# A change to a kernel

A Trainium2 kernel in raw Bass. Each change is traced through the code before it is run; then its result is given, and at the end why.

## The inputs

From the reference program:

~~~python
D_MODEL = 1024
BATCH = 1
SEQ = 256
DEPTH = 1
GDN_HEADS = 8
GDN_DK = 128
GDN_DV = 128
GDN_CONV = 4
CHUNK = 64
SC_WIDTH = D_MODEL
SC_CONV = 3
D_FF_RAW = (8 * D_MODEL + 2) // 3
D_FF = (D_FF_RAW + 255) // 256 * 256
EPS = 1e-6
N_MOD = 6
QK_W = GDN_HEADS * GDN_DK
V_W = GDN_HEADS * GDN_DV
QKV_W = 2 * QK_W + V_W
Q_OFF = 0
K_OFF = Q_OFF + QK_W
V_OFF = K_OFF + QK_W
Z_OFF = V_OFF + V_W
A_OFF = Z_OFF + V_W
BETA_OFF = A_OFF + GDN_HEADS
SCB_OFF = BETA_OFF + GDN_HEADS
SCC_OFF = SCB_OFF + SC_WIDTH
SCX_OFF = SCC_OFF + SC_WIDTH
GA_OFF = SCX_OFF + SC_WIDTH
GB_OFF = GA_OFF + D_MODEL
IN_COLS = GB_OFF + D_MODEL
N_HEADS = 16
HEAD_DIM = D_MODEL // N_HEADS
D_FF_2 = ((8 * D_MODEL // 3 + 255) // 256) * 256
CONV_WIDTH = 3
N_MIXERS = 2
MOBA_BLOCK = 256
MOBA_TOPK = 3
MOBA_QCHUNK = 32
SB_QBLOCK = 128
REL_BUCKETS = 32
REL_MAX_DIST = 128
NORM_EPS = 1e-6
NEG = -1e30
_drawn_inputs = setup_inputs
def setup_inputs(seed=0):
    out = dict(first_inputs(seed))
    for name, value in second_inputs(seed + 1).items():
        if name != "x":
            out[name + "_2"] = value
    return out
def setup_inputs(seed=0):
    import zlib
    import numpy as np
    out = dict(_drawn_inputs(seed))
    spreads = {}
    factors = {'norm1_w': 6.663,
     'gdn_a_log': 2.777,
     'gdn_norm_w': 8.0,
     'norm2_w': 8.0,
     'normf_w': 2.704,
     'attn_norm_2': 6.297,
     'ffn_norm_2': 4.148,
     'conv_b_2': 4.265,
     'final_norm_2': 2.905}
    for name, (base, spread) in spreads.items():
        noise = np.random.default_rng([zlib.crc32(name.encode()), seed]).standard_normal(out[name].shape)
        drawn = base * np.exp(spread * noise) if base else spread * noise
        out[name] = jnp.asarray(drawn.astype(out[name].dtype))
    for name, factor in factors.items():
        out[name] = (out[name] * factor).astype(out[name].dtype)
    return out
~~~

## The kernel

This version passes the check below. Parts that the changes do not touch are left out, as marked.

~~~python
from contextlib import ExitStack
import numpy as np
import concourse.bass as bass
from concourse import mybir
F32 = mybir.dt.float32
F32R = mybir.dt.float32r
ALU = mybir.AluOpType
ACT = mybir.ActivationFunctionType
T = 256
NEG = -1e30
BANKS = 8
RAW = 3
# ... lines 13 to 15 left out
STREAMS = 3
WARM = 9
LEVELS = [1, 2, 4, 8, 16, 32]
VEC = {}
_at = 0
for _name, _n in (("c", 8), ("b_ada", 48), ("b_ada_f", 16), ("norm1", 8), ("gdn_conv", 96), ("gdn_norm", 1),
                  ("sc_conv", 24), ("norm2", 8), ("normf", 8), ("attn_norm", 8), ("ffn_norm", 8),
                  ("conv2", 132), ("conv2_b", 44), ("final", 8), ("a_log", 1), ("dt", 1), ("rel", 16)):
    VEC[_name] = _at
    _at += _n
# ... lines 26 to 32 stand in the diff
EARLY = CST["cmask"]
def constants():
    c = np.zeros((128, NCST), np.float32)
# ... lines 36 to 45 stand in the diff
    return c
def distances():
    c = np.zeros((32, 768), np.float32)
    d = 255 - np.arange(384)
    n = np.maximum(d, 1).astype(np.float32)
    large = 16 + (np.log(n / np.float32(16)) / np.float32(np.log(8.0)) * np.float32(16)).astype(np.int32)
    bucket = np.where(d < 16, np.maximum(d, 0), np.minimum(large, 31))
    for e in range(384):
# ... lines 54 to 68 left out
    def up(self, *event):
        self.count += self.step
        self.at[event] = self.count
        return self.sem, self.step
    def wait_ge(self, eng, *event):
        if Signal.counting:
            return
        n = self.at[event]
        if self.known.get(id(eng), 0) < n:
            self.known[id(eng)] = n
            eng.wait_ge(self.sem, n)
class Counting:
    def then_inc(self, sem, step):
        return self
# ... lines 83 to 86 left out
    def matmul(self, out, weights, moving, start=True, stop=True, skip_group_check=True):
        return self
    def transpose(self, out, in_, eye):
        return self
    def activation(self, out, in_, fn, bias=None, scale=None, accum_out=None):
        return self
    def memset(self, out, value):
        return self
# ... lines 95 to 100 left out
    def tensor_tensor(self, out, in0, in1, op):
        return self
    def tensor_scalar(self, out, in0, s0, s1, op0, op1=None):
        return self
    def scalar_tensor_tensor(self, out, in0, scalar, in1, op0, op1):
        return self
# ... lines 107 to 120 left out
MM = dict(stop=True, skip_group_check=True)
# ... lines 122 to 124 left out
def _program(nc, a, out, ctx):
    def sb(name, shape, dt=F32, where=ctx):
        return where.enter_context(nc.sbuf_tensor(name, shape, dt))
# ... lines 128 to 135 left out
    p_mm, p_misc, p_gdn, p_att, p_norm = (signal("pe_" + n) for n in ("mm", "misc", "gdn", "att", "norm"))
    a_hi, a_ev, a_misc, a_gdn, a_att, a_norm = (signal("act_" + n) for n in ("hi", "ev", "misc", "gdn", "att", "norm"))
    v_lo, v_ev, v_misc, v_gdn, v_att, v_norm = (signal("dve_" + n) for n in ("lo", "ev", "misc", "gdn", "att", "norm"))
    g_gdn, g_norm = (signal("pool_" + n) for n in ("gdn", "norm"))
    psum = [ctx.enter_context(nc.psum_tensor(f"ps{i}", [128, 512], F32)) for i in range(BANKS)]
# ... lines 141 to 146 left out
    cst = sb("cst", [128, NCST])
# ... lines 148 to 155 left out
    mixer = ExitStack()
    QT = sb("QT", [128, 8, T], where=mixer)
    KT = sb("KT", [128, 8, T], where=mixer)
    GA = KT
    V = sb("V", [128, 8, 2, 128], where=mixer)
    ZS = sb("ZS", [128, 8, T], where=mixer)
    M = sb("M", [128, 8, T], where=mixer)
    YH = sb("YH", [128, 8, T], F32R, where=mixer)
    YL = sb("YL", [128, 8, T], F32R, where=mixer)
    G40 = sb("G40", [64, T], where=mixer)
    GH = sb("GH", [8, T], F32R, where=mixer)
    GL = sb("GL", [8, T], F32R, where=mixer)
    eyeR = sb("eyeR", [8, 8], F32R, where=mixer)
    onesR = sb("onesR", [128, 128], F32R, where=mixer)
    GC = sb("GC", [128, 2, 40], where=mixer)
    ngc = sb("ngc", [128, 2, 8], where=mixer)
    neg = sb("neg", [128, 2, 8], where=mixer)
    kdc = sb("kdc", [128, 8], where=mixer)
# ... lines 174 to 184 stand in the diff
    RB = sb("RB", [16, 384], where=phase)
    DC = sb("DC", [32, 768], where=phase)
    ffn = ExitStack()
    FH = sb("FH", [128, 22, T], F32R, where=ffn)
    FL = sb("FL", [128, 22, T], F32R, where=ffn)
    ffn.close()
    QA = sb("QA", [128, 8, T], where=phase)
# ... lines 192 to 195 left out
    heads = [dict(p=sb(f"ap{i}", [128, 384], where=phase), pt=sb(f"apt{i}", [128, 3, 128], where=phase),
                  st=sb(f"ast{i}", [128, 8], where=phase), bank=psum[4 + i]) for i in range(4)]
# ... lines 198 to 203 left out
        return vec[:, VEC[name] + i:VEC[name] + i + n]
    def flat(t, j):
        return t[:, 2 * j:2 * j + 2, :].rearrange("p a b -> p (a b)")
    def pair(buf):
        return buf[:, :].rearrange("p (a b) -> p a b", a=2)
    eye = cst[:, CST["eye"]:CST["eye"] + 128]
    ones = cst[:, CST["ones"]:CST["ones"] + 128]
# ... lines 211 to 217 stand in the diff
    items, units, products = [], [], []
    def item(src, n, **kw):
        items.append(dict(src=src, n=n, i=len(items), units=[], **kw))
        return items[-1]
    def ada_item(b, kp, rows=False):
        item(a["ada"][b, :, 2048 * kp:2048 * (kp + 1)], 2048, ada=(b, kp), rows=rows)
    def unit(it, p, c, n, kn, width, k0):
        u = len(units)
        units.append(dict(u=u, item=it, c=c, n=n, kn=kn, width=width, p=p, k0=k0, at=len(p["units"])))
        it["units"].append(u)
        p["units"].append(u)
    def product(kind, j, src, x, width=256, split=False, parts=((0, 2048),)):
# ... lines 230 to 232 left out
        k0 = 0
        for at, n in parts:
            it = item(src[:, at:at + n], n, ada=None, rows=False)
            p["items"].append(it["i"])
            for c in range(0, n, 1024):
                m = min(1024, n - c)
                unit(it, p, c, m, m // width, width, k0)
                k0 += m // width
# ... lines 241 to 356 left out
        slot, before = yield from take(acc)
        emit("turn", b, 0, slot, bank, before)
        misc.give(bank, a_misc, "row", b)
        bank, before = yield from take(misc)
# ... lines 361 to 368 left out
        bank, before = yield from take(misc)
# ... lines 370 to 381 left out
        s, before = yield from take(sq)
# ... lines 383 to 388 left out
        s, before = sq.take()
        bank, bfree = misc.take()
# ... lines 391 to 399 left out
        bank, before = misc.take()
# ... lines 401 to 408 left out
        m, before = tmp.take()
# ... lines 410 to 421 left out
        kind, j, bank = p["kind"], p["j"], p["banks"][0]
        m, before = (yield from take(tmp)) if kind == "v" else (None, None)
# ... lines 424 to 436 left out
        (s0, f0), (s1, f1) = sq.take(), sq.take()
        emit("silu", j, 0, m, s0, f0, s1, f1)
        yield
        bank, before = yield from take(misc)
# ... lines 441 to 462 left out
        bank, before = yield from take(misc)
# ... lines 464 to 516 left out
        m, before = yield from take(tmp)
# ... lines 518 to 579 left out
        elif kind in ("z", "gb", "ga"):
# ... lines 581 to 617 left out
        elif kind in ("q2", "k2", "v2"):
# ... lines 619 to 623 left out
        elif kind in ("ug", "uv"):
# ... lines 625 to 671 left out
    def operands_of(p, unit):
        src, k0, kn = p["x"][2], unit["k0"], unit["kn"]
# ... lines 674 to 740 left out
        elif src in ("yb", "m", "f", "f2"):
# ... lines 742 to 750 left out
        elif src in ("yb", "m", "f", "f2"):
# ... lines 752 to 791 left out
    def sync_engine(e):
        e.dma_start(vec[:, :], a["vec"]).then_inc(*d_vec.up("vec"))
        for it in items:
# ... lines 795 to 798 left out
            if i == named["fg", 4]["items"][0]:
                v_misc.wait_ge(e, "rb")
                e.dma_start(bass.AP(a["scratch"].tensor, 0, [[384, 16], [6144, 32], [1, 384]]),
                            RB[:, None, :].broadcast_to([16, 32, 384])).then_inc(*d_rb.up("rb"))
# ... lines 803 to 810 left out
            if i == 0:
                e.dma_start(cst[:, 0:EARLY], a["cst"][:, 0:EARLY]).then_inc(*d_cst.up("cst"))
            if i == 1:
                e.dma_start(X[:, :, :].rearrange("p a b -> p (a b)"), a["xt"]).then_inc(*d_x.up("x"))
            if i == named["ab", 0]["items"][0]:
                e.dma_start(cst[:, EARLY:NCST], a["cst"][:, EARLY:NCST]).then_inc(*d_masks.up("masks"))
# ... lines 817 to 824 left out
    def pe_product(e, u, t):
        un = units[u]
        p, k0, kn, width = un["p"], un["k0"], un["kn"], un["width"]
# ... lines 828 to 843 left out
        for k in range(kn):
# ... lines 845 to 847 left out
            else:
                ins = e.matmul(o, wh[:, k, 128 * t:128 * t + 128], x_lo[:, k0 + k, :], start=False, **MM)
        ins.then_inc(*p_mm.up(u, t))
    def pe_gdn(e, h, k, st):
        S, j = streams[st], h // 2
        bank, xz = S["bank"], S["xz"]
        if k == 0:
# ... lines 855 to 857 left out
            if before_head[h] is not None:
                a_gdn.wait_ge(e, "ln", before_head[h])
            e.matmul(bank[:, 0:T], one_hot, GH[:, :], start=True, **MM)
            e.matmul(bank[:, 0:T], one_hot, GL[:, :], start=False, **MM)
            v_misc.wait_ge(e, "l2", j, 1)
            e.transpose(bank[:, 256:384], KT[:, h, c0], eye).then_inc(*p_gdn.up(h, 0))
        elif k == 1:
            a_gdn.wait_ge(e, "eg", h)
            for c in range(2):
                e.matmul(bank[:, cs[c]], KT[:, h, cs[c]], KT[:, h, cs[c]], start=True, **MM)
            for c in range(2):
                ins = e.matmul(bank[:, 256 + 128 * c:384 + 128 * c], KT[:, h, cs[c]], QT[:, h, cs[c]], start=True, **MM)
            ins.then_inc(*p_gdn.up(h, 1))
# ... lines 871 to 877 stand in the diff
            if n == 1:
                a_gdn.wait_ge(e, "x", h)
            else:
# ... lines 881 to 927 stand in the diff
            e.matmul(bank[:, 0:T], onesR[:, :], S["sl"][:, :], start=False, **MM).then_inc(*p_gdn.up(h, k))
    def pe_attend(e, h, k, st):
        A, j, ht, rows = heads[st], h // 4, h // 2, slice(64 * (h % 2), 64 * (h % 2) + 64)
        bank = A["bank"]
        if k == 0:
            a_ev.wait_ge(e, "plain", named["q2", j]["p"])
            a_ev.wait_ge(e, "plain", named["k2", j]["p"])
            if before_attend[h] is not None:
                v_att.wait_ge(e, "lo", before_attend[h])
            v_misc.wait_ge(e, "rb")
            e.matmul(bank[:, 0:128], QA[rows, ht, 0:128], KA[rows, ht, 0:128], start=True, **MM)
            e.matmul(bank[:, 128:384], QA[rows, ht, 128:256], KA[rows, ht, 0:256], start=True, **MM).then_inc(
                *p_att.up("qk", h))
        elif k == 4:
            v_att.wait_ge(e, "p", h)
            for n in range(3):
                ins = e.transpose(bank[:, 128 * n:128 * n + 128], A["p"][:, 128 * n:128 * n + 128], eye)
            ins.then_inc(*p_att.up("turn", h))
        elif k == 5:
# ... lines 947 to 949 left out
            e.matmul(bank[rows, 0:256], VA[:, 0, vs], A["pt"][:, 0:2, :].rearrange("p a b -> p (a b)"), start=True, **MM)
            e.matmul(bank[rows, 128:256], VA[:, 1, vs], A["pt"][:, 2, :], start=False, **MM).then_inc(*p_att.up("av", h))
# ... lines 952 to 956 left out
    def tensor_engine(e):
        for ev in plan:
# ... lines 959 to 976 left out
            elif kind == "turn" and ev[2] == 1:
# ... lines 978 to 980 left out
                d_cst.wait_ge(e, "cst")
# ... lines 982 to 992 left out
            elif kind == "norm_sq":
                _, n, j, s, _, b, before = ev
                free(e, before)
                d_cst.wait_ge(e, "cst")
# ... lines 997 to 1001 left out
                e.matmul(psum[b][:, 0:T], ones, sqs[s][:, T:2 * T], start=False, **MM).then_inc(*p_norm.up("sq", n, j))
            elif kind == "norm_r" and ev[1] == N3:
                warm(e, N3, *ev[3:])
            elif kind == "close":
# ... lines 1006 to 1008 left out
                e.matmul(psum[b][:, 0:T], ones, sqs[s0][:, 0:T], start=True, **MM).then_inc(*p_norm.up("part", n))
# ... lines 1010 to 1012 left out
                e.matmul(psum[b][:, 0:T], ones, sqs[s][:, T:2 * T], start=False, **MM).then_inc(*p_norm.up("sum", n))
                warm(e, n, b2, before2)
            elif kind == "decays" and ev[1] == 3:
# ... lines 1016 to 1018 left out
                a_misc.wait_ge(e, "beta")
                for c in range(2):
                    e.transpose(psum[b][:, 64 * c:64 * c + 40], G40[0:40, cs[c]], eye[0:40, 0:40])
                e.matmul(psum[b][:, 128:136], G40[0:8, 127:128].to_broadcast([8, 128]), eye[0:8, 0:8], start=True,
                         **MM).then_inc(*p_misc.up("G"))
# ... lines 1024 to 1030 left out
            elif kind == "l2sum":
# ... lines 1032 to 1034 left out
                e.matmul(psum[b][:, :], ones, sqs[s][:, :], start=True, **MM).then_inc(*p_misc.up("l2sum", j, n))
            elif kind == "bias":
# ... lines 1037 to 1039 left out
                e.matmul(psum[b][0:16, 0:384], vec[0:32, VEC["rel"]:VEC["rel"] + 16], DC[:, 0:384], start=True,
                         **MM).then_inc(*p_misc.up("bias"))
# ... lines 1042 to 1047 left out
    def act_evacuate(e, p, m, before):
        kind, j, n = p["kind"], p["j"], p["p"]
        bank = psum[p["banks"][0]]
# ... lines 1051 to 1053 left out
        elif kind == "gb":
            v_misc.wait_ge(e, "GL")
            ins = e.activation(flat(M, j), bank[:, :], ACT.Copy)
        elif kind == "ga":
            p_gdn.wait_ge(e, 2 * j, 17)
            p_gdn.wait_ge(e, 2 * j + 1, 17)
            ins = e.activation(flat(GA, j), bank[:, :], ACT.Copy)
        elif kind == "scc":
            free(e, before)
            ins = e.activation(tmps[m][:, :], bank[:, :], ACT.Copy)
# ... lines 1064 to 1067 left out
        elif kind == "q2":
            ins = e.activation(flat(QA, j), bank[:, :], ACT.Copy, scale=0.125)
        elif kind == "k2":
            ins = e.activation(flat(KA, j), bank[:, :], ACT.Copy, scale=1.0)
        else:
            ins = e.activation(VA[:, :, 256 * j:256 * j + 256], pair(bank), ACT.Copy)
        ins.then_inc(*a_ev.up("plain", n))
    def act_gdn(e, h, k, st):
        S, b = streams[st], streams[st]["bank"]
        if k == 1:
            v_gdn.wait_ge(e, "k0", h)
# ... lines 1079 to 1097 stand in the diff
            e.activation(S["dec"][:, :, :], pair(b[:, 0:T]), ACT.Square).then_inc(*a_gdn.up("sq", h))
            a_gdn.wait_ge(e, "sq", h)
            e.activation(pair(S["sh"]), S["dec"][:, :, :], ACT.Copy).then_inc(*a_gdn.up("sh", h))
        elif k == 21:
            p_gdn.wait_ge(e, h, 20)
            g_gdn.wait_ge(e, "sl", h)
            ln_exp(e)
            e.activation(S["dec"][:, :, :], pair(b[:, 0:T]), ACT.Ln, scale=1.0 / 128, bias=eps).then_inc(
                *a_gdn.up("ln", h))
            a_gdn.wait_ge(e, "ln", h)
            e.activation(S["dec"][:, :, :], S["dec"][:, :, :], ACT.Exp, scale=-0.5).then_inc(*a_gdn.up("r", h))
    def act_attend(e, h, k, st):
        A, ht, rows = heads[st], h // 2, slice(64 * (h % 2), 64 * (h % 2) + 64)
        P, st8, b = A["p"], A["st"], A["bank"]
        if k == 2:
            v_att.wait_ge(e, "neg", h)
# ... lines 1114 to 1118 left out
        elif k == 4:
            p_att.wait_ge(e, "turn", h)
            e.activation(A["pt"][:, :, :].rearrange("p a b -> p (a b)"), b[:, 0:384], ACT.Copy).then_inc(
                *a_att.up("pt", h))
        elif k == 6:
            p_att.wait_ge(e, "av", h)
            e.activation(OH[rows, ht, :], b[rows, 0:256], ACT.Copy).then_inc(*a_att.up("hi", h))
    def act_parts(e, n, j, m):
        for i in range(2):
# ... lines 1128 to 1135 left out
            if shift is None:
                e.activation(dst, src, ACT.Copy).then_inc(*a_norm.up("hi", n, kt))
            elif i:
                e.activation(src, src, ACT.Identity, bias=shift).then_inc(*a_norm.up("shifted", n, kt))
                a_norm.wait_ge(e, "shifted", n, kt)
                e.activation(dst, src, ACT.Copy).then_inc(*a_norm.up("hi", n, kt))
            else:
                e.activation(dst, src, ACT.Identity, bias=shift).then_inc(*a_norm.up("hi", n, kt))
    def act_ln_exp(e, n, b):
        ln_exp(e)
        e.activation(R[:, :], psum[b][:, 0:T], ACT.Ln, scale=1.0 / 1024, bias=eps).then_inc(*a_norm.up("ln", n))
        a_norm.wait_ge(e, "ln", n)
        e.activation(R[:, :], R[:, :], ACT.Exp, scale=-0.5).then_inc(*a_norm.up("r", n))
    def scalar_engine(e):
        loaded[0] = None
        for ev in plan:
            kind = ev[0]
            if kind == "hi":
# ... lines 1154 to 1159 left out
                e.activation(whl[u % HALF][0][:, 0:n], raw[i % RAW][:, c:c + n], ACT.Copy).then_inc(*a_hi.up(u))
# ... lines 1161 to 1237 left out
            elif kind == "silu":
                _, j, _, m, s0, f0, s1, f1 = ev
# ... lines 1240 to 1263 left out
            elif kind == "decays":
                k = ev[1]
                if k == 0:
# ... lines 1267 to 1270 left out
                    e.activation(G40[32:40, :], psum[p["banks"][0]][32:40, 0:T], ACT.Sigmoid).then_inc(
                        *a_misc.up("beta"))
                elif k == 1:
# ... lines 1274 to 1281 left out
                    e.activation(dt_abs, dt_abs, ACT.Ln, bias=ones[0:8, 0:1]).then_inc(*a_misc.up("softplus"))
                elif k == 2:
                    v_misc.wait_ge(e, "G40")
                    e.activation(GH[:, :], G40[0:8, :], ACT.Copy).then_inc(*a_misc.up("GH"))
                    e.activation(eyeR[:, :], eye[0:8, 0:8], ACT.Copy).then_inc(*a_misc.up("eyeR"))
                    e.activation(onesR[:, :], ones, ACT.Copy).then_inc(*a_misc.up("onesR"))
                elif k == 4:
                    v_misc.wait_ge(e, "kdc")
                    e.activation(kdc[:, :], kdc[:, :], ACT.Exp).then_inc(*a_misc.up("kdc"))
                    e.activation(neg[:, :, :], GC[:, :, 0:8], ACT.Exp).then_inc(*a_misc.up("neg"))
# ... lines 1292 to 1309 left out
            elif kind == "oz" and ev[2] == 1:
                h = ev[1]
                v_gdn.wait_ge(e, "gated", h)
                finished(e, named["scout", 3])
                e.activation(YH[:, h, :], QT[:, h, :], ACT.Copy).then_inc(*a_gdn.up("oz", h))
            elif kind == "y_hi":
# ... lines 1316 to 1320 left out
                e.activation(flat(dst, j), tmps[m][:, :], ACT.Copy).then_inc(*a_ev.up("hi", src, j))
# ... lines 1322 to 1326 left out
    def dve_gdn(e, h, k, st):
        S, b, j = streams[st], streams[st]["bank"], h // 2
        xz, l2, dec = S["xz"], S["l2"], S["dec"]
        beta = [GC[:, c, 32 + h:33 + h] for c in range(2)]
        if k == 1:
            p_gdn.wait_ge(e, h, 0)
            v_misc.wait_ge(e, "neg")
            d_masks.wait_ge(e, "masks")
            if before_head[h] is not None:
                v_gdn.wait_ge(e, "normed", before_head[h])
            for c in range(2):
                e.scalar_tensor_tensor(out=dec[:, c, :], in0=b[:, cs[c]], scalar=ngc[:, c, h:h + 1], in1=cmask,
                                       op0=ALU.add, op1=ALU.add).then_inc(*v_gdn.up("dec", h, c))
            a_misc.wait_ge(e, "kdc")
            e.tensor_scalar(S["k0"][:, :], b[:, 256:384], kdc[:, h:h + 1], None, ALU.mult).then_inc(*v_gdn.up("k0", h))
        elif k == 2:
            p_gdn.wait_ge(e, h, 1)
            a_gdn.wait_ge(e, "dec", h)
# ... lines 1345 to 1384 stand in the diff
                                   in1=dec[:, :, :].rearrange("p a b -> p (a b)"), op0=ALU.mult,
                                   op1=ALU.mult).then_inc(*v_gdn.up("normed", h))
    def dve_attend(e, h, k, st):
        A, ht, rows = heads[st], h // 2, slice(64 * (h % 2), 64 * (h % 2) + 64)
        P, st8, b = A["p"], A["st"], A["bank"]
        if k == 1:
            p_att.wait_ge(e, "qk", h)
            d_u.wait_ge(e, "u")
            e.tensor_tensor_reduce(out=P[:, 0:128], in0=b[:, 0:128], in1=U[:, h, 128:256], scale=1.0, scalar=-3.0e38,
                                   op0=ALU.add, op1=ALU.max, accum_out=st8[:, 0:1]).then_inc(*v_att.up("s0", h))
            e.tensor_tensor_reduce(out=P[:, 128:384], in0=b[:, 128:384], in1=U[:, h, :], scale=1.0, scalar=-3.0e38,
                                   op0=ALU.add, op1=ALU.max, accum_out=st8[:, 1:2]).then_inc(*v_att.up("s1", h))
            v_att.wait_ge(e, "s1", h)
            e.tensor_scalar(st8[:, 2:4], st8[:, 0:2], -1.0, None, ALU.mult).then_inc(*v_att.up("neg", h))
# ... lines 1399 to 1404 left out
        elif k == 7:
            a_att.wait_ge(e, "hi", h)
            e.tensor_tensor(OL[rows, ht, :], b[rows, 0:256], OH[rows, ht, :].bitcast(F32), ALU.subtract).then_inc(
                *v_att.up("lo", h))
    def dve_conv(e, n):
        p = products[n]
        kind, j, m, b = p["kind"], p["j"], p["m"], psum[p["banks"][0]]
        up = kind in ("ug", "uv")
        off = {"q": 0, "k": 8, "v": 16, "ug": 0, "uv": 22}[kind]
        a_ev.wait_ge(e, "copy", n, 1)
        for s in (1, 2) if up else (1, 2, 3):
            for t in range(2):
# ... lines 1417 to 1424 left out
                e.scalar_tensor_tensor(out=cv, in0=b[:, T * t:T * t + T - s], scalar=tap, in1=cv, op0=ALU.mult,
                                       op1=ALU.add).then_inc(*v_ev.up("conv", n, s, t))
# ... lines 1427 to 1445 left out
    def dve_reduce(e, b, bank, previous):
# ... lines 1447 to 1451 left out
        e.tensor_reduce(adr[:, :], psum[bank][:, :].rearrange("p (a b) -> p a b", a=4), mybir.AxisListType.X,
                        ALU.add).then_inc(*v_misc.up("red", b))
# ... lines 1454 to 1456 left out
        e.tensor_tensor(col, adr[:, :], bias, ALU.add).then_inc(*v_misc.up("mod", b))
# ... lines 1458 to 1468 left out
    def dve_parts(e, n, j, m):
        kt = 2 * j
        a_norm.wait_ge(e, "hi", n, kt)
# ... lines 1472 to 1478 left out
        ins.then_inc(*v_norm.up("lo", n, kt))
    def dve_mod_scale(e, n, half):
# ... lines 1481 to 1486 left out
        e.scalar_tensor_tensor(out=w1c[:, at:at + m], in0=modc[:, 8 * blk + at:8 * blk + at + m], scalar=1.0,
                               in1=v(name, at, m), op0=ALU.add, op1=ALU.mult).then_inc(*v_norm.up("w1c", n, half))
    def residual_col(n, kt):
        return {N1: 16, N2: 40}[n] + kt
    def vector_engine(e):
        for ev in plan:
            kind = ev[0]
            if kind == "lo":
# ... lines 1495 to 1499 left out
                e.tensor_tensor(wl[:, 0:n], raw[i % RAW][:, c:c + n], wh[:, 0:n].bitcast(F32), ALU.subtract).then_inc(
# ... lines 1501 to 1507 left out
            elif kind == "ada":
                dve_ada(e, *ev[1:])
            elif kind == "scale":
                dve_scale(e, *ev[1:])
            elif kind == "parts":
                dve_parts(e, *ev[1:])
            elif kind == "mod_scale":
# ... lines 1515 to 1520 stand in the diff
                d_vec.wait_ge(e, "vec")
                ins = e.tensor_tensor(modc[:, 4 * blk:4 * blk + 4], psum[b][:, 0:4], v("b_ada", 4 * blk, 4), ALU.add)
                ins.then_inc(*v_misc.up(*(("mod", 0) if blk == 0 else ("turn", 1))))
                if blk == 0:
                    v_misc.at[("turn", 0)] = v_misc.at[("mod", 0)]
            elif kind == "red" and ev[2] == 1:
                dve_reduce(e, ev[1], ev[4], ev[5])
# ... lines 1528 to 1533 left out
            elif kind == "residual":
                _, n, j, pn = ev
                p = products[pn]
                b = psum[p["banks"][0]]
                finished(e, p)
                if n in (N1, N2):
                    mod_ready(e, *((4, 5) if n == N1 else (10, 11)))
                    for kt in (2 * j, 2 * j + 1):
                        x_written(e, n, kt)
                        c = residual_col(n, kt)
                        e.scalar_tensor_tensor(out=X[:, kt, :], in0=b[:, T * (kt % 2):T * (kt % 2) + T],
                                               scalar=modc[:, c:c + 1], in1=X[:, kt, :], op0=ALU.mult,
                                               op1=ALU.add).then_inc(*v_ev.up("x", n, kt))
                else:
                    x_written(e, n, 2 * j)
                    x_written(e, n, 2 * j + 1)
                    e.tensor_tensor(flat(X, j), flat(X, j), b[:, :], ALU.add).then_inc(*v_ev.up("x", n, 2 * j + 1))
                    v_ev.at[("x", n, 2 * j)] = v_ev.at[("x", n, 2 * j + 1)]
            elif kind == "close":
                n, p = ev[1], products[ev[2]]
                for i in range(2):
# ... lines 1555 to 1557 left out
                    if n in (N1, N2):
                        mod_ready(e, *((4, 5) if n == N1 else (10, 11)))
                        c = residual_col(n, kt)
                        e.scalar_tensor_tensor(out=X[:, kt, :], in0=b[:, 0:T], scalar=modc[:, c:c + 1], in1=X[:, kt, :],
                                               op0=ALU.mult, op1=ALU.add).then_inc(*v_ev.up("x", n, kt))
                    else:
                        e.tensor_tensor(X[:, kt, :], X[:, kt, :], b[:, 0:T], ALU.add).then_inc(*v_ev.up("x", n, kt))
# ... lines 1565 to 1571 left out
            elif kind == "l2":
# ... lines 1573 to 1575 left out
                e.tensor_tensor(dst, dst, sqs[s][:, :], ALU.mult).then_inc(*v_misc.up("l2", j, n))
            elif kind == "decays":
                k = ev[1]
                if k == 0:
                    p = products[ev[3]]
                    a_misc.wait_ge(e, "beta")
                    e.tensor_scalar(dt_y, psum[p["banks"][0]][0:8, 0:T], vec[0:8, VEC["dt"]:VEC["dt"] + 1], None,
                                    ALU.add).then_inc(*v_misc.up("dt_y"))
                elif k == 2:
                    a_misc.wait_ge(e, "softplus")
                    e.scalar_tensor_tensor(out=dt_g, in0=dt_y, scalar=0.0, in1=dt_abs, op0=ALU.max,
                                           op1=ALU.add).then_inc(*v_misc.up("softplus"))
# ... lines 1588 to 1590 left out
                    for c in range(2):
                        e.tensor_tensor_scan(G40[0:8, cs[c]], ones[0:8, :], dt_g[:, cs[c]], 0.0, ALU.mult,
                                             ALU.add).then_inc(*v_misc.up(*(("G40",) if c else ("G40", 0))))
                    a_misc.wait_ge(e, "GH")
                    e.tensor_tensor(GL[:, :], G40[0:8, :], GH[:, :].bitcast(F32), ALU.subtract).then_inc(
# ... lines 1596 to 1604 left out
                    e.tensor_scalar(neg[:, :, :], neg[:, :, :], -1.0, None, ALU.mult).then_inc(*v_misc.up("neg"))
# ... lines 1606 to 1615 left out
            elif kind == "scx":
# ... lines 1617 to 1619 left out
                e.tensor_tensor(tmps[m][:, :], tmps[m][:, :], psum[p["banks"][0]][:, :], ALU.mult).then_inc(
# ... lines 1621 to 1636 left out
            elif kind == "scb":
# ... lines 1638 to 1640 left out
                e.tensor_tensor(tmps[m][:, :], tmps[m][:, :], psum[p["banks"][0]][:, :], ALU.mult).then_inc(
                    *v_ev.up("scb", p["j"]))
                v_ev.at[("value", "yb", p["j"])] = v_ev.at[("scb", p["j"])]
            elif kind == "scout":
# ... lines 1645 to 1647 left out
                e.tensor_tensor(flat(M, j), flat(M, j), psum[p["banks"][0]][:, :], ALU.mult).then_inc(
                    *v_ev.up("scout", j))
            elif kind == "proj":
# ... lines 1651 to 1654 left out
                e.tensor_tensor(tmps[m][:, :], flat(GA, j), psum[p["banks"][0]][:, :], ALU.mult).then_inc(
# ... lines 1656 to 1658 left out
                e.tensor_tensor(tmps[m][:, :], tmps[m][:, :], flat(M, j), ALU.add).then_inc(*v_ev.up("value", "m", j))
            elif kind == "fu":
# ... lines 1661 to 1663 left out
                e.tensor_tensor(tmps[m][:, :], tmps[m][:, :], psum[p["banks"][0]][:, :], ALU.mult).then_inc(
# ... lines 1665 to 1672 left out
            elif kind == "y_lo":
                _, src, j, m = ev
                high, low = {"yb": (YH, YL), "m": (HH, HL), "f": (FH, FL), "f2": (FH2, FL2)}[src]
                a_ev.wait_ge(e, "hi", src, j)
                e.tensor_tensor(flat(low, j), tmps[m][:, :], flat(high, j).bitcast(F32), ALU.subtract).then_inc(
                    *v_ev.up("lo", src, j))
            elif kind == "bias":
                b = ev[3]
                p_misc.wait_ge(e, "bias")
                e.tensor_tensor(RB[:, :], psum[b][0:16, 0:384], DC[0:16, 384:768], ALU.add).then_inc(*v_misc.up("rb"))
# ... lines 1683 to 1686 left out
                        x_ready(e, N5, kt)
                        e.scalar_tensor_tensor(out=X[:, kt, :], in0=X[:, kt, :], scalar=v("final", kt), in1=R[:, :],
                                               op0=ALU.mult, op1=ALU.mult).then_inc(*v_norm.up("final", kt))
    def pool_engine(e):
        for ev in plan:
            kind = ev[0]
            if kind == "gdn_out":
# ... lines 1694 to 1709 stand in the diff
                    e.tensor_tensor(pair(S["sl"]), S["dec"][:, :, :], pair(S["sh"]).bitcast(F32),
                                    ALU.subtract).then_inc(*g_gdn.up("sl", h))
            elif kind == "parts":
                _, n, j, m = ev
                kt = 2 * j + 1
                a_norm.wait_ge(e, "hi", n, kt)
                e.tensor_tensor(HL[:, kt, :], tmps[m][:, T:2 * T], HH[:, kt, :].bitcast(F32), ALU.subtract).then_inc(
                    *g_norm.up("lo", n, kt))
            elif kind == "sq":
                _, n, j, s, _, s0 = ev
                a_norm.wait_ge(e, "sq", n, j)
                e.tensor_tensor(sqs[s][:, 0:T], sqs[s][:, 0:T], sqs[s][:, T:2 * T], ALU.add).then_inc(
                    *g_norm.up(*(("sum", n, j) if j else ("part", n, 0))))
                if j:
                    g_norm.wait_ge(e, "sum", n, j)
                    g_norm.wait_ge(e, "part", n, j - 1)
                    e.tensor_tensor(sqs[s][:, 0:T], sqs[s0][:, 0:T], sqs[s][:, 0:T], ALU.add).then_inc(
# ... lines 1727 to 1734 left out
    for engine in (sync_engine, tensor_engine, vector_engine, scalar_engine, pool_engine):
# ... lines 1736 to 1811 left out
~~~

## The check

Each version is built for the chip and then run in the instruction-level simulator with its race detector on. The run must end, and the outputs must be finite and agree with the reference within bounds. A version can fail by a data race, a semaphore race, a deadlock, NaN or inf, wrong values, a read of memory that it has not written, or a refusal by the build. The simulator fills memory that was never written with NaN and refuses most reads of bytes that still belong to an earlier tile. The race detector takes semaphore waits and drains, with what follows from them, as order. Queue order serves between TensorE's matmuls and transposes, except in the row-tile case below; on another engine it does not order a compute instruction's write after an earlier compute instruction's read, whatever the distance. It also counts as data races, when nothing orders them, two engines on one PSUM bank and 32-partition quadrant, reads included; two matmuls from different row tiles of one tiling mode into one bank and quadrant; and two Pool instructions in which different Q7 cores both read or both write the same 16 partitions, the cores being counted from each operand's start partition. A wait on an engine's compute instruction covers its earlier compute instructions. Most reads of SBUF or PSUM bytes last written under another tensor's name are refused, padding included.

## Change 1, to the kernel above

~~~diff
--- before.py
+++ after.py
@@ -26,7 +26,7 @@
 NVEC = _at
 CST = {}
 _at = 0
-for _name, _n in (("eye", 128), ("ones", 128), ("eps", 1), ("lnq", 1), ("cmask", 128), ("lev", 6 * 128)):
+for _name, _n in (("eye", 128), ("ones", 128), ("eps", 1), ("lnq", 1), ("cmask", 128), ("eye64", 64), ("lev", 6 * 64)):
     CST[_name] = _at
     _at += _n
 NCST = _at
@@ -36,10 +36,11 @@
     i = np.arange(128)
     c[:, CST["eye"]:CST["eye"] + 128] = np.eye(128)
     c[:, CST["cmask"]:CST["cmask"] + 128] = np.where(i[None, :] >= i[:, None], 0.0, NEG)
+    s, t = i[:, None] % 64, i[None, 0:64]
+    c[:, CST["eye64"]:CST["eye64"] + 64] = s == t
     for n, m in enumerate(LEVELS):
-        s, t = i[:, None], i[None, :]
         lev = (s // (2 * m) == t // (2 * m)) & (s // m % 2 == 0) & (t // m % 2 == 1)
-        c[:, CST["lev"] + 128 * n:CST["lev"] + 128 * (n + 1)] = np.where(lev, -1.0 if n == 0 else 1.0, 0.0)
+        c[:, CST["lev"] + 64 * n:CST["lev"] + 64 * (n + 1)] = np.where(lev, -1.0 if n == 0 else 1.0, 0.0)
     c[:, CST["ones"]:CST["ones"] + 128] = 1.0
     c[:, CST["eps"]] = 1e-6
     c[:, CST["lnq"]] = -0.5 * np.log(128.0)
@@ -174,11 +175,14 @@
     dt_y, dt_abs, dt_g = (M[0:8, n, :] for n in range(3))
     streams = [dict(
         dec=sb(f"dec{i}", [128, 2, 128], where=mixer), l2=sb(f"l2{i}", [128, 2, 128], where=mixer),
-        qk=sb(f"qk{i}", [128, 2, 128], where=mixer), d0=sb(f"d0{i}", [128, 2, 128], where=mixer),
-        d1=sb(f"d1{i}", [128, 2, 128], where=mixer), xz=sb(f"xz{i}", [128, 2, 2, 128], where=mixer),
-        y=sb(f"y{i}", [128, 2, 128], where=mixer), k0=sb(f"k0{i}", [128, 128], where=mixer),
-        qg=sb(f"qg{i}", [128, 128], where=mixer), sh=sb(f"sh{i}", [128, T], F32R, where=mixer),
-        sl=sb(f"sl{i}", [128, T], F32R, where=mixer), bank=psum[8 - STREAMS + i]) for i in range(STREAMS)]
+        qk=sb(f"qk{i}", [128, 2, 128], where=mixer), lc=sb(f"lc{i}", [128, 2, 64], where=mixer),
+        d0=sb(f"d0{i}", [128, 2, 64], where=mixer), d1=sb(f"d1{i}", [128, 2, 64], where=mixer),
+        xz=sb(f"xz{i}", [128, 2, 2, 64], where=mixer), y=sb(f"y{i}", [128, 2, 64], where=mixer),
+        inv=sb(f"inv{i}", [128, 2, 128], where=mixer), v=sb(f"v{i}", [128, 2, 128], where=mixer),
+        s1=sb(f"s1{i}", [128, 128], where=mixer),
+        k0=sb(f"k0{i}", [128, 128], where=mixer), qg=sb(f"qg{i}", [128, 128], where=mixer),
+        sh=sb(f"sh{i}", [128, T], F32R, where=mixer), sl=sb(f"sl{i}", [128, T], F32R, where=mixer),
+        bank=psum[8 - STREAMS + i]) for i in range(STREAMS)]
     mixer.close()
     phase = ExitStack()
     U = sb("U", [128, 16, T], where=phase)
@@ -211,7 +215,8 @@
     eps = cst[:, CST["eps"]:CST["eps"] + 1]
     lnq = cst[:, CST["lnq"]:CST["lnq"] + 1]
     cmask = cst[:, CST["cmask"]:CST["cmask"] + 128]
-    lev = cst[:, CST["lev"]:CST["lev"] + 768].rearrange("p (a b) -> p a b", a=6)
+    lev = cst[:, CST["lev"]:CST["lev"] + 384].rearrange("p (a b) -> p a b", a=6)
+    eye64 = cst[:, CST["eye64"]:CST["eye64"] + 64]
     lo, hi = slice(0, 64), slice(64, 128)
     c0, c1 = slice(0, 128), slice(128, 256)
     cs = (c0, c1)
@@ -871,7 +876,8 @@
         elif k == 2:
             v_gdn.wait_ge(e, "z", h)
             for c in range(2):
-                ins = e.transpose(bank[:, cs[c]], xz[:, 1, c, :], eye)
+                for g in (lo, hi):
+                    ins = e.matmul(bank[g, 64 * c:64 * c + 64], xz[g, 1, c, :], eye64[g, :], start=True, **MM)
             ins.then_inc(*p_gdn.up(h, 2))
         elif k < 13 and k % 2:
             n = (k - 1) // 2
@@ -881,47 +887,50 @@
                 v_gdn.wait_ge(e, "xz", h, n - 1)
             g_gdn.wait_ge(e, "d", h, n)
             for c in range(2):
-                ins = e.matmul(bank[:, cs[c]], S[f"d{n % 2}"][:, c, :], xz[:, 0, c, :], start=True, **MM)
+                for g in (lo, hi):
+                    ins = e.matmul(bank[g, 64 * c:64 * c + 64], S[f"d{n % 2}"][g, c, :], xz[g, 0, c, :], start=True,
+                                   **MM)
             ins.then_inc(*p_gdn.up(h, k))
         elif k < 13:
             n = (k - 2) // 2
             a_gdn.wait_ge(e, "y", h, n)
             for c in range(2):
-                if n < 5:
-                    e.matmul(bank[:, cs[c]], xz[:, 1, c, :], S["y"][:, c, :], start=True, **MM)
-                else:
-                    e.matmul(bank[lo, 64 * c:64 * c + 64], xz[lo, 1, c, lo], S["y"][lo, c, lo], start=True, **MM)
+                for g in (lo, hi) if n < 5 else (lo,):
+                    e.matmul(bank[g, 64 * c:64 * c + 64], xz[g, 1, c, :], S["y"][g, c, :], start=True, **MM)
             for c in range(2):
-                ins = e.matmul(bank[:, 256 + 128 * c:384 + 128 * c], S["y"][:, c, :], xz[:, 1, c, :], start=True, **MM)
+                for g in (lo, hi):
+                    ins = e.matmul(bank[g, 128 + 64 * c:192 + 64 * c], S["y"][g, c, :], xz[g, 1, c, :], start=True,
+                                   **MM)
             ins.then_inc(*p_gdn.up(h, k))
         elif k == 13:
-            v_gdn.wait_ge(e, "xz", h, 5)
+            v_gdn.wait_ge(e, "x5", h)
             for c in range(2):
-                ins = e.matmul(bank[hi, 64 * c:64 * c + 64], S["l2"][lo, c, hi], xz[lo, 0, c, lo], start=True, **MM)
+                ins = e.matmul(bank[hi, 64 * c:64 * c + 64], S["l2"][lo, c, hi], xz[lo, 0, c, :], start=True, **MM)
             ins.then_inc(*p_gdn.up(h, k))
         elif k == 14:
             a_gdn.wait_ge(e, "y64", h)
+            v_gdn.wait_ge(e, "inv_hi", h)
             for c in range(2):
-                ins = e.matmul(bank[lo, 64 * c:64 * c + 64], S["y"][hi, c, lo], xz[hi, 1, c, hi], start=True, **MM)
+                ins = e.matmul(bank[lo, 64 * c:64 * c + 64], S["y"][hi, c, :], S["inv"][hi, c, hi], start=True, **MM)
             ins.then_inc(*p_gdn.up(h, k))
         elif k == 15:
-            v_gdn.wait_ge(e, "z64", h)
+            v_gdn.wait_ge(e, "inv", h)
             a_misc.wait_ge(e, "vturn", j)
-            e.matmul(bank[:, c0], xz[:, 1, 0, :], V[:, h, 0, :], start=True, **MM).then_inc(*p_gdn.up(h, k))
+            e.matmul(bank[:, c0], S["inv"][:, 0, :], V[:, h, 0, :], start=True, **MM).then_inc(*p_gdn.up(h, k))
         elif k == 16:
             v_gdn.wait_ge(e, "v0", h)
-            e.matmul(bank[:, c0], S["k0"][:, :], S["y"][:, 0, :], start=True, **MM).then_inc(*p_gdn.up(h, k))
+            e.matmul(bank[:, c0], S["k0"][:, :], S["v"][:, 0, :], start=True, **MM).then_inc(*p_gdn.up(h, k))
         elif k == 17:
             a_gdn.wait_ge(e, "s1", h)
-            e.matmul(bank[:, c0], KT[:, h, c1], S["d0"][:, 1, :], start=True, **MM).then_inc(*p_gdn.up(h, k))
+            e.matmul(bank[:, c0], KT[:, h, c1], S["s1"][:, :], start=True, **MM).then_inc(*p_gdn.up(h, k))
         elif k == 18:
             v_gdn.wait_ge(e, "r1", h)
-            e.matmul(bank[:, c0], xz[:, 1, 1, :], S["y"][:, 1, :], start=True, **MM).then_inc(*p_gdn.up(h, k))
+            e.matmul(bank[:, c0], S["inv"][:, 1, :], S["lc"][:, :, :].rearrange("p a b -> p (a b)"), start=True, **MM).then_inc(*p_gdn.up(h, k))
         elif k == 19:
             v_gdn.wait_ge(e, "v1", h)
-            e.matmul(bank[:, c0], S["y"][:, 0, :], S["qk"][:, 0, :], start=True, **MM)
-            e.matmul(bank[:, c1], S["d0"][:, 1, :], S["qg"][:, :], start=True, **MM)
-            e.matmul(bank[:, c1], S["d0"][:, 0, :], S["qk"][:, 1, :], start=False, **MM).then_inc(*p_gdn.up(h, k))
+            e.matmul(bank[:, c0], S["v"][:, 0, :], S["qk"][:, 0, :], start=True, **MM)
+            e.matmul(bank[:, c1], S["s1"][:, :], S["qg"][:, :], start=True, **MM)
+            e.matmul(bank[:, c1], S["v"][:, 1, :], S["qk"][:, 1, :], start=False, **MM).then_inc(*p_gdn.up(h, k))
         elif k == 20:
             g_gdn.wait_ge(e, "sl", h)
             e.matmul(bank[:, 0:T], onesR[:, :], S["sh"][:, :], start=True, **MM)
@@ -1079,19 +1088,24 @@
             ln_exp(e)
             e.activation(S["qg"][:, :], b[:, c1], ACT.Exp).then_inc(*a_gdn.up("eg", h))
             e.activation(S["dec"][:, :, :], S["dec"][:, :, :], ACT.Exp).then_inc(*a_gdn.up("dec", h))
+        elif k == 2:
+            v_gdn.wait_ge(e, "l2", h, 1)
+            for g in (lo, hi):
+                e.activation(S["lc"][g, :, :], S["l2"][g, :, g], ACT.Copy).then_inc(
+                    *a_gdn.up(*(("lc", h) if g is hi else ("lc_lo", h))))
         elif k == 3:
             p_gdn.wait_ge(e, h, 2)
-            e.activation(S["xz"][:, 0, :, :], pair(b[:, 0:T]), ACT.Copy).then_inc(*a_gdn.up("x", h))
+            e.activation(S["xz"][:, 0, :, :], pair(b[:, 0:128]), ACT.Copy).then_inc(*a_gdn.up("x", h))
         elif 4 <= k < 13 and k % 2 == 0:
             n = (k - 2) // 2
             p_gdn.wait_ge(e, h, k - 1)
-            e.activation(S["y"][:, :, :], pair(b[:, 0:T]), ACT.Copy).then_inc(*a_gdn.up("y", h, n))
+            e.activation(S["y"][:, :, :], pair(b[:, 0:128]), ACT.Copy).then_inc(*a_gdn.up("y", h, n))
         elif k == 14:
             p_gdn.wait_ge(e, h, 13)
-            e.activation(S["y"][hi, :, lo], pair(b[hi, 0:128]), ACT.Copy).then_inc(*a_gdn.up("y64", h))
+            e.activation(S["y"][hi, :, :], pair(b[hi, 0:128]), ACT.Copy).then_inc(*a_gdn.up("y64", h))
         elif k == 17:
             p_gdn.wait_ge(e, h, 16)
-            e.activation(S["d0"][:, 1, :], b[:, c0], ACT.Copy).then_inc(*a_gdn.up("s1", h))
+            e.activation(S["s1"][:, :], b[:, c0], ACT.Copy).then_inc(*a_gdn.up("s1", h))
         elif k == 20:
             p_gdn.wait_ge(e, h, 19)
             e.activation(QT[:, h, :], b[:, 0:T], ACT.Copy).then_inc(*a_gdn.up("o", h))
@@ -1345,40 +1359,41 @@
             for c in range(2):
                 e.scalar_tensor_tensor(out=l2[:, c, :], in0=b[:, cs[c]], scalar=beta[c], in1=dec[:, c, :],
                                        op0=ALU.mult, op1=ALU.mult).then_inc(*v_gdn.up("l2", h, c))
-            v_gdn.wait_ge(e, "l2", h, 1)
-            e.tensor_tensor(xz[:, 1, :, :], l2[:, :, :], lev[:, 0:1, :].broadcast_to([128, 2, 128]),
+            e.tensor_tensor(S["qk"][:, :, :], pair(b[:, 256:512]), dec[:, :, :], ALU.mult).then_inc(*v_gdn.up("qk", h))
+            a_gdn.wait_ge(e, "lc", h)
+            e.tensor_tensor(xz[:, 1, :, :], S["lc"][:, :, :], lev[:, 0:1, :].broadcast_to([128, 2, 64]),
                             ALU.mult).then_inc(*v_gdn.up("zl", h))
-            e.tensor_tensor(S["qk"][:, :, :], pair(b[:, 256:512]), dec[:, :, :], ALU.mult).then_inc(*v_gdn.up("qk", h))
-            v_gdn.wait_ge(e, "zl", h)
-            e.tensor_tensor(xz[:, 1, :, :], xz[:, 1, :, :], cst[:, None, 0:128].broadcast_to([128, 2, 128]),
-                            ALU.add).then_inc(*v_gdn.up("z", h))
             a_gdn.wait_ge(e, "eg", h)
             e.tensor_tensor(S["qg"][:, :], S["qg"][:, :], QT[:, h, c1], ALU.mult).then_inc(*v_gdn.up("qg", h))
+            v_gdn.wait_ge(e, "zl", h)
+            e.tensor_tensor(xz[:, 1, :, :], xz[:, 1, :, :], eye64[:, None, :].broadcast_to([128, 2, 64]),
+                            ALU.add).then_inc(*v_gdn.up("z", h))
         elif 5 <= k < 13 and k % 2:
             n = (k - 3) // 2
             p_gdn.wait_ge(e, h, k - 1)
             xz4 = xz[:, :, :, :].rearrange("p a b c -> p (a b c)")
-            e.tensor_tensor(xz4, xz4, b[:, :], ALU.subtract).then_inc(*v_gdn.up("xz", h, n))
+            e.tensor_tensor(xz4, xz4, b[:, 0:T], ALU.subtract).then_inc(*v_gdn.up("xz", h, n))
         elif k == 13:
             p_gdn.wait_ge(e, h, 12)
-            e.tensor_tensor(xz[lo, 0, :, lo], xz[lo, 0, :, lo], pair(b[lo, 0:128]), ALU.subtract).then_inc(
+            e.tensor_tensor(xz[lo, 0, :, :], xz[lo, 0, :, :], pair(b[lo, 0:128]), ALU.subtract).then_inc(
                 *v_gdn.up("x5", h))
-            e.tensor_tensor(xz[:, 1, :, :], xz[:, 1, :, :], pair(b[:, 256:512]), ALU.subtract).then_inc(
-                *v_gdn.up("xz", h, 5))
+            for g in (lo, hi):
+                e.tensor_tensor(S["inv"][g, :, g], xz[g, 1, :, :], pair(b[g, 128:256]), ALU.subtract).then_inc(
+                    *v_gdn.up("inv_hi" if g is hi else "inv_lo", h))
         elif k == 15:
             p_gdn.wait_ge(e, h, 14)
-            e.tensor_tensor(xz[lo, 1, :, hi], xz[lo, 1, :, hi], pair(b[lo, 0:128]), ALU.subtract).then_inc(
-                *v_gdn.up("z64", h))
+            e.tensor_scalar(S["inv"][lo, :, hi], pair(b[lo, 0:128]), -1.0, None, ALU.mult).then_inc(
+                *v_gdn.up("inv", h))
         elif k == 16:
             p_gdn.wait_ge(e, h, 15)
-            e.tensor_scalar(S["y"][:, 0, :], b[:, c0], beta[0], None, ALU.mult).then_inc(*v_gdn.up("v0", h))
+            e.tensor_scalar(S["v"][:, 0, :], b[:, c0], beta[0], None, ALU.mult).then_inc(*v_gdn.up("v0", h))
         elif k == 18:
             p_gdn.wait_ge(e, h, 17)
-            e.scalar_tensor_tensor(out=S["y"][:, 1, :], in0=b[:, c0], scalar=neg[:, 1, h:h + 1], in1=V[:, h, 1, :],
+            e.scalar_tensor_tensor(out=S["lc"][:, :, :].rearrange("p a b -> p (a b)"), in0=b[:, c0], scalar=neg[:, 1, h:h + 1], in1=V[:, h, 1, :],
                                    op0=ALU.mult, op1=ALU.add).then_inc(*v_gdn.up("r1", h))
         elif k == 19:
             p_gdn.wait_ge(e, h, 18)
-            e.tensor_scalar(S["d0"][:, 0, :], b[:, c0], beta[1], None, ALU.mult).then_inc(*v_gdn.up("v1", h))
+            e.tensor_scalar(S["v"][:, 1, :], b[:, c0], beta[1], None, ALU.mult).then_inc(*v_gdn.up("v1", h))
         elif k == 21:
             a_gdn.wait_ge(e, "r", h)
             e.scalar_tensor_tensor(out=QT[:, h, :], in0=QT[:, h, :], scalar=v("gdn_norm"),
@@ -1515,6 +1530,8 @@
                 dve_mod_scale(e, *ev[1:])
             elif kind == "begin":
                 e.memset(G40[:, :], 0.0).then_inc(*v_misc.up("zero"))
+                for S in streams:
+                    e.memset(S["inv"][hi, :, lo], 0.0).then_inc(*v_misc.up("zero_inv"))
             elif kind == "turn" and ev[2] == 1:
                 _, blk, _, s, b, _ = ev
                 p_misc.wait_ge(e, "turn", blk)
@@ -1694,16 +1711,16 @@
                 _, h, k, st = ev
                 S = streams[st]
                 if k == 2:
-                    v_gdn.wait_ge(e, "l2", h, 1)
+                    a_gdn.wait_ge(e, "lc", h)
                     for n in (1, 2):
-                        e.tensor_tensor(S[f"d{n % 2}"][:, :, :], S["l2"][:, :, :],
-                                        lev[:, n:n + 1, :].broadcast_to([128, 2, 128]), ALU.mult).then_inc(
+                        e.tensor_tensor(S[f"d{n % 2}"][:, :, :], S["lc"][:, :, :],
+                                        lev[:, n:n + 1, :].broadcast_to([128, 2, 64]), ALU.mult).then_inc(
                             *g_gdn.up("d", h, n))
                 elif k in (4, 6, 8):
                     n = (k - 2) // 2
                     p_gdn.wait_ge(e, h, k - 1)
-                    e.tensor_tensor(S[f"d{n % 2}"][:, :, :], S["l2"][:, :, :],
-                                    lev[:, n + 2:n + 3, :].broadcast_to([128, 2, 128]), ALU.mult).then_inc(
+                    e.tensor_tensor(S[f"d{n % 2}"][:, :, :], S["lc"][:, :, :],
+                                    lev[:, n + 2:n + 3, :].broadcast_to([128, 2, 64]), ALU.mult).then_inc(
                         *g_gdn.up("d", h, n + 2))
                 elif k == 20:
                     a_gdn.wait_ge(e, "sh", h)
~~~

### Trace

1. The hunks, in order.
- Constants: adds `eye64` (64 columns); `lev` becomes 6×64.
- `constants()`: fills both from `s = i % 64`.
- `streams`: new `lc`, `inv`, `v`, `s1`; `d0`, `d1`, `xz` and `y` go to width 64.
- Views `lev` (384 columns) and `eye64`.
- `pe_gdn` k=2 to 12: each matmul is split over `g in (lo, hi)`. k=13 to 19 use `inv`, `v`, `s1`, `lc` and new waits.
- `act_gdn`: a new k=2 step writes `lc`; the copies narrow to `b[:, 0:128]`.
- `dve_gdn`: k=2 is reordered; k=13 and k=15 write `inv`; k=18 writes `lc`.
- "begin": memsets of `inv[hi, :, lo]`.
- Pool: reads `lc` and waits on `"lc"`.

2. Space and constants. Floats per partition per stream before: dec, l2, qk, d0, d1, y at 256 each, xz 512, k0 and qg 128 each, sh and sl 256 each, 2816 in all. After: 768 + lc 128 + d0, d1 256 + xz 256 + y 128 + inv 256 + v 256 + s1 128 + 256 + 512 = 2944. That is 1536 bytes more over three streams. `cst` shrinks from 768 to 448 columns, 1280 bytes less. The growth is small. `eye64` lies after `cmask`, so the "masks" DMA loads it, and `d_masks.wait_ge(e, "masks")` at DVE k=1 precedes `"z"`, which PE k=2 waits on.

3. Does the new ACT step k=2 run at all? The dispatch lines that call `act_gdn` are left out. If it runs, it waits on `"l2", h, 1` and copies `l2[g, :, g]` (64×2×64) to `lc[g, :, :]`. DVE's `"zl"` and Pool's `d` products then wait on `"lc"`. ACT waits on a DVE event issued before DVE's own wait on `"lc"`, so no cycle forms.

4. Do the lo and hi matmuls collide in PSUM at k=2 to 12? The check counts matmuls from different row tiles of one tiling mode into one bank and quadrant.
- c=0, g=lo: rows 0–63, output `bank[0:64, 0:64]`, quadrants 0 and 1.
- c=0, g=hi: rows 64–127, output partitions 64–127, quadrants 2 and 3.
- c=1 repeats this at columns 64:128.

In every one of these steps, row tile lo writes only quadrants 0–1 and row tile hi only 2–3. Within a step the rule is not met. Every matmul has `start=True`, which clears bits and not data, so the neighbouring columns survive.

5. Do row tiles cross between steps?
- k=12 (n=5): lo→lo at columns 0:128; lo→lo and hi→hi at columns 128:256.
- k=13: row tile lo (`l2[lo, c, hi]`, `xz[lo, 0, c, :]`) writes `bank[hi, …]`, which row tile hi wrote at k=12. PE waits `"x5"`, and that DVE op follows `p_gdn.wait_ge(e, h, 12)`. Ordered by that chain.
- k=14: row tile hi writes `bank[lo, …]`. It waits `"y64"`, which follows PE 13, which follows `"x5"`. Closed the same way.

6. What guards PE k=13 against DVE's other reads of the bank? The old wait was `"xz", h, 5`, the last DVE op of step 13. The new wait is `v_gdn.wait_ge(e, "x5", h)`, the first of three. DVE at k=13 issues:
- `"x5"`: reads `b[lo, 0:128]`, quadrants 0–1.
- `"inv_lo"`: reads `b[lo, 128:256]`, quadrants 0–1.
- `"inv_hi"`: reads `b[hi, 128:256]`, quadrants 2–3.

PE k=13 writes `bank[hi, 0:64]` and `bank[hi, 64:128]`, quadrants 2–3 of the same bank. A wait on `"x5"` covers DVE's earlier instructions, not the two after it. Going the other way, `"inv_hi"` has only `p_gdn.wait_ge(e, h, 12)` in front of it, not 13. The first wait on `"inv_hi"` stands at PE k=14, after the k=13 matmuls have been issued.

Could another stream's waits order the pair? A PE wait for another head placed between k=12 and k=13 would have to name a DVE event after this head's `"inv_hi"`, or an event of another engine that had waited for one. The interleaving lines are left out. The last head, or a head running alone at that point, has no such neighbour guaranteed, and the printed code supplies none.

The columns are disjoint (0:128 against 128:256). The Trainium skill, "PSUM — Partial Sum Buffer", states that a different address in the same bank and quadrant still collides, and the check counts it. For head 0, PE's write of `bank[64:128, 0:128]` and DVE's read of `b[64:128, 128:256]` are unordered: a PSUM bank conflict.

7. The next access to the same quadrants. ACT k=14 reads `b[hi, 0:128]` after `p_gdn.wait_ge(e, h, 13)`. That chain also reaches only `"x5"`, so ACT's read and DVE's `"inv_hi"` read are two engines on one bank and quadrant with no order. This is a second instance of the fault. PE k=14 itself writes `bank[lo, …]` after `"inv_hi"`, which covers `"inv_lo"`.

8. Who writes `inv` before k=15 reads `inv[:, 0, :]`?
- `[lo, :, lo]` and `[hi, :, hi]`: DVE at k=13.
- `[lo, :, hi]`: DVE at k=15, as −1 × PSUM. This matches the old subtraction from a block that the masks left at zero.
- `[hi, :, lo]`: the "begin" memset, never overwritten.

All four are DVE writes, covered by the wait on `"inv"`. The memsets increment `v_misc` under one name three times; the count stays monotone. Fully written.

9. Reuse of `lc`. DVE k=18 overwrites it. Its last Pool read is at k=8 (`d`, n+2 = 5), which PE k=11 waits on, and DVE k=18 waits on PE 17. PE k=18 reads it after `"r1"`. The next head's ACT k=2 write follows its `"l2"`, which follows DVE k=1's wait on `"normed"` of the previous head, downstream of PE 18. Ordered both ways.

10. The reordered DVE k=2. `"qk"` reads the bank before `"z"`, so PE k=2's wait on `"z"` covers it. `"z"` waits on `"zl"`. `"qg"` now precedes `"z"`, which covers its read at k=19. The removed self-wait on `"l2", h, 1` is replaced by the chain through `"lc"`. No gap.

11. Values and layout. The odd steps write `bank[:, 0:128]`. The even steps put the x update at 0:128 and the z update at 128:256, which matches the flattening `p (a b c)` of `xz` against `b[:, 0:T]`. k=2 computes `xz[g,1,c].T @ eye64[g]`, the per-block transpose. With m ≤ 32, blocks of 2m ≤ 64 stay inside the diagonal halves, so the masks are equivalent. `v` and `s1` are written at k=16, 17 and 19 before their reads, under `"v0"`, `"s1"` and `"v1"`.

12. Weighing. The arithmetic, the initial writes, the space and the tiling within steps all close. The fault is the narrowed wait at PE k=13, which leaves `"inv_hi"` unordered against a TensorE write and a ScalarE read in quadrants 2–3 of the stream's bank. A remaining doubt is the unprinted dispatch of ACT k=2. The forecast is a data race from the PSUM bank conflict, met at step 13 of a head.

Verdict before the run: it fails with a data race (chance of passing: 6 in 100).

### Result

The version failed with a data race.

~~~text
PsumBankConflict: PSUM bank conflict (core 0): PE WRITE(ps5) and the earlier DVE READ(ps5) both use PSUM bank 5, partitions 64-95, and nothing orders them: the earlier instruction is DVE instruction #161 and engine PE is only synchronized with DVE instructions through #159.
Prior Instruction I-8728 : DVE TensorTensor out=[dt.float32@inv0_set+16448:[[256, 64], [128, 2], [1, 64]]] in=[dt.float32@xz0_set+16512:[[256, 64], [1, 128]], dt.float32@ps5_set+32896:[[512, 64], [1, 128]]] op=AluOpType.subtract  update:S[s_dve_gdn]++1
Current Instruction I-1165 :  PE Matmult wait:S[s_dve_gdn]>=30 out=[dt.float32@ps5_set+32768:[[512, 64], [1, 64]]] in=[dt.float32@xz0_set:[[256, 64], [1, 64]], dt.float32@l20_set+64:[[256, 64], [1, 64]]] start_tensor_calc=True stop_tensor_calc=True tile_size=(64, 64) tile_position=(0, 64) 
~~~

## Trying a fix

Step 6 found it: DVE #161 is `"inv_hi"`, reading `b[hi, 128:256]` of ps5; the PE matmul at tile_position (0, 64) is k=13, whose `"x5"` wait (>=30) reaches only #159. PE k=13 must wait on `"inv_hi"`, which also orders step 7's ACT read.

~~~diff
--- before.py
+++ after.py
@@ -904,5 +904,5 @@
             ins.then_inc(*p_gdn.up(h, k))
         elif k == 13:
-            v_gdn.wait_ge(e, "x5", h)
+            v_gdn.wait_ge(e, "inv_hi", h)
             for c in range(2):
                 ins = e.matmul(bank[hi, 64 * c:64 * c + 64], S["l2"][lo, c, hi], xz[lo, 0, c, :], start=True, **MM)
~~~

The count of `"inv_hi"` is two above that of `"x5"`, so the wait covers all three DVE reads of the bank, and ACT k=14 inherits the order through PE 13. `"inv_hi"` waits only for PE 12, so no cycle arises. The remaining risk is a hidden second fault: the shifted stream buffers may overlap later tensors whose guards are left out. The other printed waits close, which outweighs it. Chance of passing: 86 in 100.

The patched version passed the check.

The run confirms the order: the patched version passed the check, though it was not run on a chip. The patch cures the fault. PE step 13 can no longer overlap `"inv_lo"`, which reads other quadrants, or `"inv_hi"`, where the overlap was the fault. The same wait at PE step 14 is now redundant and could be dropped. ACT's conflict at step 14 was not reported or tested alone.

## Why change 1 failed

The rule comes from the check and the Trainium skill, "PSUM — Partial Sum Buffer": two engines on one bank and quadrant must be ordered, even at different addresses. The earlier kernel was protected here by the wait on `"xz", h, 5`, the last DVE read of that step.

A chip would be harmed when the two overlap (not run): that page reports a collision error and wrong data for the colliding reader.

The trace in hindsight. Step 6 decided it, and it holds. Recounted, 2816, 2944, 1536 and 1280 hold. One statement in step 2 is false: `cst` itself goes from 1154 to 834 columns, and 768 to 448 is the old `lev` part against the new `eye64` and `lev` parts; the 320 columns saved, 1280 bytes, stand. Step 1 is too wide in one place: at k=12 (n=5) the matmul for the x update runs for `lo` alone, by `for g in (lo, hi) if n < 5 else (lo,)`, as step 5 has it.

Step 3 rested on left-out dispatch lines; the patched version, which differs in one wait, passed with its waits on `"lc"`, so ACT k=2 runs in the simulator. Step 6 left the interleaving open; the message settles that no other stream's wait ordered the pair in stream 0. Step 7's conflict is not reported by the first run, which stopped earlier.

To carry over. When a change splits one PSUM evacuation into several instructions or moves a wait to an earlier event, check that the next access to that bank by another engine, read or write, is ordered after the last earlier access to every quadrant it touches, even where the columns differ.
